# A change to a kernel

A Trainium2 kernel in Tile. Each change is traced through the code before it is run; then its result is given, and at the end why.

## The inputs

From the reference program:

~~~python
D_MODEL = 1024
BATCH = 1
SEQ = 256
DEPTH = 1
PLE_DIM = 256
HEAD_DIM = 64
D_MIX = D_MODEL
SB_HEADS = D_MIX // 2 // HEAD_DIM
RET_HEADS = D_MIX // 2 // HEAD_DIM
SB_WIDTH = SB_HEADS * HEAD_DIM
RET_WIDTH = RET_HEADS * HEAD_DIM
D_IN = 3 * SB_WIDTH + 4 * RET_WIDTH
Q_BLOCK = 128
RET_CHUNK = 128
ROPE_BASE = 10000.0
N_EXPERTS = 32
TOP_K = 4
D_EXPERT = D_MODEL
SWIGLU_LIMIT = 7.0
SWIGLU_ALPHA = 1.702
MOE_BLOCK = 128
EPS = 1e-6
DEPTH_2 = 2
CHUNK = 64
N_MIXERS = 2
N_LAYERS_A = (DEPTH_2 + 1) // 2
N_LAYERS_B = DEPTH_2 // 2
SGU_BLOCK = 128
SGU_WIDTH = 2 * D_MODEL
SGU_GROUPS = 16
SGU_GROUP_DIM = SGU_WIDTH // SGU_GROUPS
RWKV_HEAD_DIM = 64
RWKV_HEADS = D_MODEL // RWKV_HEAD_DIM
DECAY_LORA = 64
AAA_LORA = 64
MV_LORA = 32
GATE_LORA = 128
FFN_HIDDEN = 4 * D_MODEL
RMS_EPS = 1e-6
LN_EPS = 1e-5
GN_EPS = 64e-5
_drawn_inputs = setup_inputs
def setup_inputs(seed=0):
    out = dict(first_inputs(seed))
    for name, value in second_inputs(seed + 1).items():
        if name != "x":
            out[name + "_2"] = value
    return out
def setup_inputs(seed=0):
    import zlib
    import numpy as np
    out = dict(_drawn_inputs(seed))
    spreads = {}
    factors = {'sb_q_gain': 3.634,
     'sb_k_gain': 2.885,
     'b_up_gate': 5.627,
     'b_down': 6.476,
     'g_ple_norm': 8.0,
     'sgu_b_in_2': 6.988,
     'sgu_ln_g_2': 5.258,
     'sgu_ln_b_2': 8.0,
     'rwkv_w_lora_a_2': 8.0,
     'rwkv_w_lora_b_2': 8.0,
     'rwkv_a0_2': 7.311,
     'rwkv_k_k_2': 29.043,
     'rwkv_k_a_2': 5.419,
     'rwkv_ln_g_2': 6.317,
     'rwkv_ln_b_2': 28.106}
    for name, (base, spread) in spreads.items():
        noise = np.random.default_rng([zlib.crc32(name.encode()), seed]).standard_normal(out[name].shape)
        drawn = base * np.exp(spread * noise) if base else spread * noise
        out[name] = __import__('jax').numpy.asarray(drawn.astype(out[name].dtype))
    for name, factor in factors.items():
        out[name] = (out[name] * factor).astype(out[name].dtype)
    return out
~~~

## The kernel

This version passes the check below. Parts that the changes do not touch are left out, as marked.

~~~python
from contextlib import ExitStack
from itertools import chain
import numpy as np
import concourse.bass as bass
import concourse.tile as tile
from concourse import mybir
F32 = mybir.dt.float32
F32R = mybir.dt.float32r
BF16 = mybir.dt.bfloat16
I32 = mybir.dt.int32
U32 = mybir.dt.uint32
AF = mybir.ActivationFunctionType
ALU = mybir.AluOpType
AX = mybir.AxisListType
S = 256
D = 1024
KD = D // 128
# ... lines 18 to 24 left out
LOOK = 2
# ... lines 26 to 81 left out
    strict, incl, one = q[:, None] < q[None, :], q[:, None] <= q[None, :], np.ones((64, 64))
# ... lines 83 to 95 left out
    out, at = {}, 0
# ... lines 97 to 107 left out
class Net:
    def __init__(self, tc, ctx, a):
# ... lines 110 to 113 left out
        self.small = ctx.enter_context(tc.tile_pool(name="small", bufs=2))
# ... lines 115 to 159 left out
    def get(self):
        _, v, room = self.live.pop(0)
# ... lines 162 to 174 left out
    def split(self, src, pool, tag, bufs, engine=None):
        shape = [128] + list(src.shape[1:])
        hi = pool.tile(shape, F32R, tag=tag + "h", name=tag + "h", bufs=bufs)
        lo = pool.tile(shape, F32R, tag=tag + "l", name=tag + "l", bufs=bufs)
        return self.split_to(src, hi, lo, engine)
    def split_to(self, src, hi, lo, engine=None):
        nc = self.nc
        nc.scalar.activation(out=hi, in_=src, func=AF.Copy)
        (engine or nc.vector).tensor_tensor(lo, src, hi.bitcast(F32), op=ALU.subtract)
        return hi, lo
    def fill(self, engine=None):
        while self.gp and len(self.grans) < LOOK and self.live and self.live[0][0] in "TW":
            self.fill_one(engine)
    def fill_one(self, engine=None, parts=1):
        shape = self.next_half().shape
        hi, lo = (self.gp.tile(list(shape), F32R, tag=t, name=t, bufs=LOOK + 1) for t in ("gh", "gl"))
        self.fill_to(hi, lo, engine, parts)
    def next_half(self):
        kind, w, _ = self.live[0]
# ... lines 194 to 197 left out
    def fill_to(self, hi, lo, engine=None, parts=1):
# ... lines 199 to 215 left out
    def granules(self, ctx, side="right"):
        if self.gp:
            return
        self.gp = ctx.enter_context(self.tc.tile_pool(name="gran", bufs=1, side=side))
# ... lines 220 to 224 left out
    def mm3(self, out, stat, mov, first, last):
        mm = self.nc.tensor.matmul
        mm(out, stat[0], mov[0], start=first, stop=False)
        mm(out, stat[0], mov[1], start=False, stop=False)
        mm(out, stat[1], mov[0], start=False, stop=last)
    def bank(self, tag, bufs, shape=(128, 512)):
        return self.ps.tile(list(shape), F32, tag=tag, name=tag, bufs=bufs)
    def acc(self):
        return self.bank("acc", 4)
# ... lines 234 to 248 left out
    def col(self, name):
        o, n = self.coff[name]
        return self.ct[:, o : o + n]
# ... lines 252 to 254 left out
    def load_tables(self, n, pool, engine=None, more=0):
        at, width = offsets([(name, v.shape[1]) for name, v in const_tables()[n].items()])
        t = pool.tile([128, width + more], F32, name=f"tab{n}")
        (engine or self.nc.scalar).dma_start(out=t, in_=self.a[f"consts{n}"])
# ... lines 259 to 261 left out
    def tab(self, name):
        return self.tabs[name]
# ... lines 264 to 289 left out
    def factors(self, rs=None, rstd=None):
# ... lines 291 to 293 left out
            rs = self.small.tile([128, NT], F32, tag="rs", name="rs")
# ... lines 295 to 318 left out
    def turn(self, x, n):
        banks = [self.ms(), self.ms()] if n else [self.tp(), self.tp()]
# ... lines 321 to 326 left out
    def turned(self, banks, n, evac, between=None):
# ... lines 328 to 334 left out
    def halves_T(self, x, evac, between=None):
        banks, self.ahead = self.ahead or self.turn(x, 0), None
# ... lines 337 to 340 left out
        def late(meanwhile=lambda: None):
            banks = self.turn(x, 1)
# ... lines 343 to 345 left out
    def to_T3(self, x, gain, pool, between=None):
        nc = self.nc
        hi = pool.tile([128, KD, S], F32R, tag="xTh", name="xTh")
        lo = pool.tile([128, KD, S], F32R, tag="xTl", name="xTl")
# ... lines 350 to 353 left out
    def proj_T(self, get, nk, finish, begun=None, then=None, by_token=False):
        pp = {(t, c): self.acc() for c in range(2) for t in range(NT)}
# ... lines 356 to 379 left out
    def chunk_T(self, x, after={}):
        pp = [self.acc() for t in range(NT)]
# ... lines 382 to 390 left out
    def chunk_W(self, x, finish, after={}):
        pp = [self.acc() for m in range(4)]
        for k0 in range(0, KD, 4):
            for m0 in range(0, 4, 2):
                w = self.gran()
                order = [(m, kk) for m in range(2) for kk in range(4)] if k0 else [(m, kk) for kk in range(4) for m in range(2)]
                for m, kk in order:
                    k = k0 + kk
                    self.mm3(pp[m0 + m][:, :S], [v[:, kk, m * 128 : (m + 1) * 128] for v in w], [v[:, k] for v in x], k == 0, k == KD - 1)
                if k0:
                    for m in range(2):
                        finish(m0 + m, pp[m0 + m][:, :S])
                n = k0 // 2 + m0 // 2
                if n in after:
                    after[n]()
    def chunk_raw(self, x, finish, after={}):
        pp = [self.acc() for m in range(4)]
        for k0 in range(0, KD, 4):
            w = self.get()
            for m0 in range(0, 4, 2):
                order = [(m, kk) for m in range(2) for kk in range(4)] if k0 else [(m, kk) for kk in range(4) for m in range(2)]
                for m, kk in order:
                    k, ms = k0 + kk, slice((m0 + m) * 128, (m0 + m + 1) * 128)
                    self.nc.tensor.matmul(pp[m0 + m][:, :S], w[:, kk, ms], x[:, k], start=k == 0, stop=k == KD - 1)
                if m0:
                    self.free()
                if k0:
                    for m in range(2):
                        finish(m0 + m, pp[m0 + m][:, :S])
                n = k0 // 2 + m0 // 2
# ... lines 421 to 448 left out
    def mixers(self, x, xs, room, begin, moe_consts):
        with ExitStack() as ctx, ExitStack() as early:
            self.granules(ctx, "left")
            mr = ctx.enter_context(self.tc.tile_pool(name="mxr", bufs=1))
            mp = early.enter_context(self.tc.tile_pool(name="mx", bufs=1, side="right"))
            def done():
                early.close()
                self.extend(room.enter_context(self.tc.tile_pool(name="more", bufs=1, side="right")), MORE)
# ... lines 457 to 463 left out
    def rope_tables(self, mp, pos_i, rope):
# ... lines 465 to 469 left out
        for t in range(NT):
            nc.vector.tensor_scalar(ang[:, 0, t], self.tab("inv_freq"), pos[:, t : t + 1], None, op0=ALU.mult)
# ... lines 472 to 491 left out
        for nm, gname in (("rq", "rq_gain"), ("rk", "rk_gain")):
            tab = mp.tile([128, 2, NT, 64], F32, name="rope" + nm)
            for half in range(2):
                for i in range(2):
                    src = half if i == 0 else 1 - half
                    g = self.row(gname)[:, src * 32 : src * 32 + 32].unsqueeze(1).to_broadcast([128, NT, 32])
                    nc.vector.scalar_tensor_tensor(
                        tab[:, i, :, half * 32 : half * 32 + 32], sc[:, 1 - i], -1.0 if i and not half else 1.0, g, op0=ALU.mult, op1=ALU.mult
                    )
            rope[nm] = tab
            yield
    def _mixers(self, x, xs, mp, mr, done, begin, moe_consts):
        nc = self.nc
        H, HD = 8, 64
        ident = self.tab("ident")
# ... lines 507 to 513 left out
        nc.vector.tensor_scalar(sbq, self.col("sbq"), 0.125, None, op0=ALU.mult)
        self.load_rows()
        pos_i = self.load_positions(mp)
        xT, late = self.to_T3(x, self.col("g_mix"), mr, lambda: self.fill_one(parts=2))
        rgT = mr.tile([128, 4, S], F32, name="rgT")
        raws, psum, T, V, rope = {}, {}, {}, {}, {}
        def chunk(nm):
            pp = psum[nm] = [self.acc() for t in range(NT)]
# ... lines 522 to 528 left out
        def heads(nm):
# ... lines 530 to 532 left out
            for t in range(NT):
# ... lines 534 to 536 left out
                nc.scalar.activation(out=flat(raw[:, t]), in_=pp[t], func=AF.Copy, scale=rs_x[:, t : t + 1])
# ... lines 538 to 540 left out
            if nm[0] == "r":
                nc.vector.tensor_tensor(rs, rs, self.tab(nm + "_dec"), op=ALU.mult)
# ... lines 543 to 545 left out
            if nm[0] == "r":
                rot = mp.tile([128, NT, H, HD], F32, name="rot", tag="raw", bufs=3)
                tab = [rope[nm][:, i].unsqueeze(2).to_broadcast([128, NT, H, HD]) for i in range(2)]
                for t in range(NT):
                    tmp = mp.tile([128, H, HD], F32, name="tmp", tag="sq", bufs=3)
                    for half in range(2):
                        o, i = slice(half * 32, half * 32 + 32), slice(32 - half * 32, 64 - half * 32)
                        nc.gpsimd.tensor_tensor(tmp[:, :, o], raw[:, t, :, i], tab[1][:, t, :, o], op=ALU.mult)
                    nc.vector.tensor_tensor(rot[:, t], raw[:, t], tab[0][:, t], op=ALU.mult)
# ... lines 555 to 560 left out
        def heads_T(nm):
            raw = raws[nm]
            out = T[nm] = qT if nm[1] == "q" else mp.tile([128, 4, S], F32, name="kT", tag="kT")
            for pr in range(0, 4, 2):
# ... lines 565 to 569 left out
                if nm[1] == "q":
                    for h in range(2):
                        hs = slice(64 * h, 64 * h + 64)
                        o = out[hs, pr : pr + 2, h]
                        nc.scalar.activation(out=o, in_=p3[hs], func=AF.Copy, scale=sbq[hs] if nm == "aq" else 1.0)
                else:
                    nc.scalar.activation(out=out[:, pr : pr + 2], in_=p3, func=AF.Copy, scale=self.col("sbk") if nm == "ak" else 1.0)
                yield
        def values(nm):
            v = V[nm] = mp.tile([128, NT, 576], F32, name=nm)
            nc.gpsimd.memset(v[:, :, 512:], 0.0)
            for t in range(NT):
                nc.scalar.activation(out=v[:, t, :512], in_=psum[nm][t], func=AF.Copy, scale=rs_x[:, t : t + 1])
# ... lines 583 to 591 left out
        def sb_scores():
            for h in range(H):
                nc.vector.tensor_tensor(z[:, h], scores("a", h), self.tab("sbneg"), op=ALU.add)
# ... lines 595 to 597 left out
        def softplus():
# ... lines 599 to 601 left out
            for zf, sf in parts:
                nc.scalar.activation(out=sf, in_=sf, func=AF.Ln, bias=1.0)
                nc.vector.scalar_tensor_tensor(sf, zf, 0.0, sf, op0=ALU.max, op1=ALU.add)
                yield
        def sb_weights(h0):
            for h in range(h0, h0 + 4):
                p = self.ms()
                s = sp[h // 4][:, h % 4]
                nc.tensor.matmul(p[:, :384], self.tab("ge"), s, start=True, stop=False)
                nc.tensor.matmul(p[:, 128:256], self.tab("ones"), s[:, 256:384], start=False, stop=True)
# ... lines 612 to 614 left out
        def sb_values(pr0):
            av = V["av"]
            for pr in (pr0, pr0 + 1):
# ... lines 618 to 625 left out
                nc.scalar.activation(out=catT[:, pr], in_=p[:, :256], func=AF.Copy)
                yield
        def ret_scores(i):
            s = scs[i] = mp.tile([128, 4, 384], F32, name=f"scs{i}", tag=f"sp{i}")
            for h in range(4):
                nc.vector.tensor_tensor(s[:, h], scores("r", 4 * i + h), self.tab("retmask"), op=ALU.mult)
                yield
        def ret_values(t):
            for h0 in range(0, H, 4):
# ... lines 635 to 645 left out
                nc.scalar.activation(out=yb[:, t, h0 : h0 + 4], in_=p.rearrange("p (j d) -> p j d", j=4)[:, :, :64], func=AF.Copy)
                yield
        def gate(rsb):
            pp = [self.acc() for m in range(4)]
            for k0 in range(0, KD, 4):
                for m0 in range(0, 4, 2):
                    w = self.gran()
                    for m in range(m0, m0 + 2):
                        for kk in range(4):
                            k = k0 + kk
                            self.mm3(
                                pp[m][:, :S], [v[:, kk, (m - m0) * 128 : (m - m0 + 1) * 128] for v in w], [v[:, k] for v in xT],
# ... lines 658 to 662 left out
        def normed(t, engine=nc.vector):
# ... lines 664 to 677 left out
        def yb_T():
            for pr in range(0, 4, 2):
# ... lines 680 to 683 left out
                for j in range(2):
                    o = catT[:, 4 + pr + j]
                    nc.scalar.activation(
                        out=o, in_=pt[:, j * S : (j + 1) * S], func=AF.Identity, scale=self.col("gn_g")[:, pr + j : pr + j + 1],
                        bias=self.col("gn_b")[:, pr + j : pr + j + 1],
# ... lines 689 to 721 left out
        after = normed(1, nc.gpsimd)
# ... lines 723 to 735 left out
    def route(self, x, mp, tp_):
        nc = self.nc
        hT = tp_.tile([128, KD, S], F32, name="mhT", tag="mhT")
        rs = mp.tile([128, NT], F32, name="mrs")
# ... lines 740 to 746 left out
        sums = tp_.tile([128, NT], F32, name="sums")
        hot = tp_.tile([128, NT, 4, EXP], F32, name="hot")
        wr = self.wr.rearrange("p k e -> p (k e)")
        banks = [self.acc() for t in range(NT)]
        def evac(k, p):
            g = self.col("g_ffn")[:, k : k + 1]
            if k % 2:
                nc.scalar.activation(out=hT[:, k], in_=p, func=AF.Copy, scale=g)
            else:
                nc.vector.tensor_scalar(hT[:, k], p, g, None, op0=ALU.mult)
        def logits(t, n):
            for k in range(4 * n, 4 * n + 4):
                nc.tensor.matmul(
                    banks[t][:, :128], hT[:, k, t * 128 : (t + 1) * 128], wr[:, k * EXP : k * EXP + 128], start=k == 0, stop=k == KD - 1
# ... lines 761 to 764 left out
        iota = self.tab("iota")[:, :EXP].unsqueeze(1).to_broadcast([128, 4, EXP])
        def chosen(t):
            logits(t, 1)
            nc.vector.scalar_tensor_tensor(lg[:, t], banks[t][:, :EXP], rs[:, t : t + 1], self.row("b_router"), op0=ALU.mult, op1=ALU.add)
# ... lines 769 to 776 left out
        self.expert_biases(tp_.tile([128, NT, D], F32, name="bias", tag="mhT"))
# ... lines 778 to 801 left out
    def down_biases(self, x, gates, pool):
# ... lines 803 to 805 left out
        for t in range(NT):
            nc.tensor.transpose(p[:EXP, t * 128 : (t + 1) * 128], gates[:, t], self.tab("ident"))
        nc.scalar.activation(out=gT, in_=p[:EXP, :S], func=AF.Copy)
# ... lines 809 to 816 left out
    def moe_consts(self, res):
# ... lines 818 to 823 left out
        nc.gpsimd.tensor_copy(self.lt16, self.tab("lt"))
# ... lines 825 to 827 left out
        nc.gpsimd.tensor_copy(self.sel16, self.tab("sel")[:96])
# ... lines 829 to 844 left out
    def onehot(self, slots, rs, engine=None):
        o = self.ma.tile([128, NT, 2, CAP], F32, name="oh", tag="oh")
        for i, (rank, e) in enumerate(slots):
            for t in range(NT):
                (engine or self.nc.gpsimd).tensor_scalar(
                    o[:, t, i], self.tab("slot"), rank[:, t, e : e + 1], rs[:, t : t + 1], op0=ALU.is_equal, op1=ALU.mult
                )
        return o.rearrange("p t i s -> p t (i s)")
    def gated_onehot(self, slots, gates, engine=None):
        g = self.ma.tile([128, NT, 2, CAP], F32, name="go", tag="go")
        for i, (rank, e) in enumerate(slots):
            for t in range(NT):
                (engine or self.nc.gpsimd).tensor_scalar(
                    g[:, t, i], self.tab("slot"), rank[:, t, e : e + 1], gates[:, t, e : e + 1], op0=ALU.is_equal, op1=ALU.mult
# ... lines 859 to 866 left out
    def gained(self, c, p, xeT):
        nc = self.nc
        k = 4 * c
        g = self.col("g_ffn")[:, k : k + 4]
# ... lines 871 to 881 left out
    def gather_late(self, o, xs, xeT):
        banks = [self.ms() for _ in range(2)]
        for c, p in enumerate(banks):
            self.gathered(c, p, o, xs)
            yield
        for c, p in enumerate(banks):
            self.gained(c, p, xeT)
    def gate_T(self, go, goT):
        nc = self.nc
        p = self.tp()
        for t in range(NT):
            nc.tensor.transpose(p[:, t * 128 : (t + 1) * 128], go[:, t], self.tab("ident"))
        nc.scalar.activation(out=goT, in_=p[:, :S], func=AF.Copy)
# ... lines 895 to 897 left out
    def up(self, sel, xeT, pieces, between=(), behind=None, at=None, gap=()):
        nc = self.nc
        between = iter(between)
        banks = [self.acc() for _ in range(4)]
        for k in range(KD):
            w = next(pieces)
            for n, p in enumerate(banks):
# ... lines 905 to 910 left out
            elif k == at:
                for _ in between:
                    pass
        for _ in between:
# ... lines 915 to 918 left out
        for n, p in enumerate(banks):
# ... lines 920 to 925 left out
        def gated(c):
            g, l = (self.mp.tile([128, 256], F32, name=t, tag=t, bufs=2) for t in "gl")
            o = h[:, c : c + 256]
            half = slice(c % 512, c % 512 + 256)
            nc.vector.tensor_scalar(g, banks[c // 512][:, half], 7.0, None, op0=ALU.min)
            nc.scalar.activation(out=o, in_=g, func=AF.Sigmoid, scale=1.702)
            yield
            nc.vector.tensor_scalar(l, banks[2 + c // 512][:, half], 7.0, -7.0, op0=ALU.min, op1=ALU.max)
# ... lines 934 to 938 left out
        def turned(k, n):
            p = self.tp()
            for j in range(n):
                nc.tensor.transpose(p[:, j * 128 : (j + 1) * 128], hs[:, (k + j) // 2, (k + j) % 2], self.tab("ident"))
            nc.scalar.activation(out=hT[:, k : k + n].rearrange("p j s -> p (j s)"), in_=p[:, : n * 128], func=AF.Copy)
# ... lines 944 to 955 left out
        for _ in gap:
            pass
        return hT, {2: lambda: turned(4, 4)}
    def down(self, h, pieces):
        nc = self.nc
        hT, rest = h
        banks = [self.acc() for _ in range(2)]
        for k in range(KD):
# ... lines 964 to 967 left out
            for c, p in enumerate(banks):
# ... lines 969 to 975 left out
        for c, p in enumerate(banks):
            nc.scalar.activation(out=y[:, c * 512 : (c + 1) * 512], in_=p, func=AF.Copy)
        return y
    def down_last(self, x, h, pieces, goT):
# ... lines 980 to 982 left out
        more = self.combine(x, y, goT)
        for c in range(2):
            p = self.acc()
# ... lines 986 to 1001 left out
            if not c:
                nc.scalar.activation(out=o, in_=p, func=AF.Copy)
        next(pieces)
        self.later(lambda: nc.scalar.activation(out=o, in_=p, func=AF.Copy))
        self.later(lambda: self.fill_one(parts=2))
        for _ in range(2):
# ... lines 1008 to 1017 left out
    def moe(self, x, xs, room, opened, aside={}):
        nc, tc, a = self.nc, self.tc, self.a
        with ExitStack() as c:
# ... lines 1021 to 1026 left out
            m0 = first.enter_context(tc.tile_pool(name="moe0", bufs=1))
            steps = self.route(x, m1, m0)
# ... lines 1029 to 1034 left out
            self.up_biases(m1, m0)
            def behind():
                first.close()
                self.mp = ctx.enter_context(tc.tile_pool(name="moe", bufs=1))
# ... lines 1039 to 1043 left out
            for e in range(0, EXP, 2):
                between = [more] if e else [(None,), gather, self.down_biases(x, gates, m0), self.gate_T(go, goT)]
                gap = ()
                if e == MIDDLE:
                    for _ in more:
# ... lines 1049 to 1069 left out
    def pair_pieces(self, last):
# ... lines 1071 to 1079 left out
        if last:
            for _ in range(8):
# ... lines 1082 to 1085 left out
    def overflow(self, x, xs, rank, gates, rs):
        nc, tc, a = self.nc, self.tc, self.a
        most = nc.values_load(self.most, min_val=0, max_val=S)
        with tc.If(most > CAP):
            with tc.tile_pool(name="ovf", bufs=1) as op, tc.For_i(0, EXP, 1) as e:
# ... lines 1091 to 1109 left out
                for base in range(CAP, S, 2 * CAP):
# ... lines 1111 to 1118 left out
                    for _ in chain(self.gather(self.onehot(slots, rs), xs, xeT), self.gate_T(self.gated_onehot(slots, ge), goT)):
                        pass
                    for _ in self.combine(x, self.down(self.up([se, se], xeT, ps), ps), goT):
                        pass
    def ple_ahead(self, pool):
        nc, tc, a = self.nc, self.tc, self.a
        self.pe = pool.tile([128, NT, D], F32, name="pe")
        with tc.tile_pool(name="plea", bufs=1) as pp:
# ... lines 1127 to 1129 left out
            for k in range(2):
                for t in range(NT):
                    nc.tensor.transpose(pt[:, (k * NT + t) * 128 :][:, :128], p[:, t, k * 128 : (k + 1) * 128], self.tab("ident"))
# ... lines 1133 to 1144 left out
    def ple(self, x):
        nc, tc, a = self.nc, self.tc, self.a
        with ExitStack() as ctx:
            xT, late = self.to_T3(x, self.col("g_ple"), self.xp)
# ... lines 1149 to 1152 left out
            def finish(t, c, b):
                cs = slice(c * 512, (c + 1) * 512)
                o = gate[:, t, cs]
                nc.scalar.activation(out=o, in_=b, func=AF.Sigmoid, scale=rs[:, t : t + 1])
# ... lines 1157 to 1198 left out
    def sgu_consts(self, res):
# ... lines 1200 to 1202 left out
        with tc.tile_pool(name="sguw", bufs=1) as sp:
# ... lines 1204 to 1211 left out
            for g in range(0, 16, 4):
                p = self.tp()
                for j in range(4):
                    nc.tensor.transpose(p[:, j * 128 : (j + 1) * 128], ws[:, g + j], self.tab("ident"))
                nc.vector.tensor_copy(flat(self.wsT, g), p)
            for g in range(0, 16, 4):
                p = self.ms()
                nc.tensor.matmul(p[0:1], self.tab("ones")[:, 0:1], flat(self.wsT, g), start=True, stop=True)
                nc.scalar.activation(out=flat(rhs[0:1], g), in_=p[0:1], func=AF.Copy)
            for g in range(0, 16, 4):
# ... lines 1222 to 1224 left out
                nc.scalar.activation(out=flat(self.se, g), in_=p, func=AF.Copy)
# ... lines 1226 to 1231 left out
    def sgu(self, x):
        nc, tc, a = self.nc, self.tc, self.a
        with ExitStack() as ctx:
            sp = ctx.enter_context(tc.tile_pool(name="sgu", bufs=1))
            self.granules(ctx)
            xT, late = self.to_T3(x, self.col("nmix")[:, 0:8], self.xp)
            self.fill()
            rs = self.small.tile([128, NT], F32, tag="rs", name="rs")
# ... lines 1240 to 1252 left out
            for c in range(4):
# ... lines 1254 to 1257 left out
                after = {1 + 2 * t: lambda c=c, t=t, p=p: values(c, t, p) for t, p in enumerate(pp)}
# ... lines 1259 to 1269 left out
            def finish(n):
                def f(m, p):
# ... lines 1272 to 1274 left out
                    nc.scalar.activation(out=u[:, m], in_=z, func=AF.Gelu, bias=self.col("sgu_bu")[:, m : m + 1])
# ... lines 1276 to 1278 left out
            def gated(g):
# ... lines 1280 to 1283 left out
                nc.vector.scalar_tensor_tensor(
                    s, p[:, :S].rearrange("p (t i) -> p t i", t=NT), self.col("sgu_g")[:, g : g + 1],
# ... lines 1286 to 1301 left out
    def _rwkv(self, x, rp, gc, ctx):
        nc, tc, a = self.nc, self.tc, self.a
        NCH, C, HP = 4, 64, 8
        ident = self.tab("ident")
        small, col = self.small, self.col
        mm = nc.tensor.matmul
# ... lines 1308 to 1311 left out
        self.load_tables(2, rp, nc.sync)
        sel = self.tab("sel64")
        ar = rp.tile([128, 2, HP, S], F32, name="ar")
        kz = rp.tile([128, 16, 3, C], F32, name="kz", tag="kz")
        sg = rp.tile([128, S], F32, name="sg")
        pc = rp.tile([128, HP, NCH], F32, name="pc")
        bon = rp.tile([128, NCH, 8], F32, name="bon")
        bonus = rp.tile([128, HP, 2], F32, name="bonus")
        ka1 = rp.tile([128, HP], F32, name="ka1")
        kk, r = ar[:, 0], ar[:, 1]
        kzm = kz.rearrange("p (m c) b t -> p m c b t", c=NCH)
        k2 = lambda m, n=None: kzm[:, m % 4 if n is None else slice(m % 4, m % 4 + n), :, 2 * (m // 4)]
        by_c = lambda v: v.rearrange("p (c t) -> p c t", c=NCH)
        keyed = lambda m, c: kz[:, m % 4 * NCH + c, m // 4 : m // 4 + 2].rearrange("p b t -> p (b t)")
        tiles = [self.scratch() for _ in range(7)]
        view = lambda t: t.rearrange("p (m s) -> p m s", m=HP)
        kka, pinv, cum = (view(t) for t in tiles[:3])
        xk, xr, xv = (view(t) for t in tiles[3:6])
        rm2 = right.enter_context(tc.tile_pool(name="rm2", bufs=1, side="right"))
        rm = left.enter_context(tc.tile_pool(name="rm", bufs=1))
        self.load_tables(3, rm, nc.sync)
        la = rm.tile([128, KD, 128], F32, name="la")
# ... lines 1334 to 1340 stand in the diff
        for o, wa, wb in ((0, "rwkv_w_lora_a_2", "rwkv_w_lora_b_2"), (64, "rwkv_a_lora_a_2", "rwkv_a_lora_b_2")):
            nc.sync.dma_start(out=la[:, :, o : o + 64], in_=a[wa][0].rearrange("(k p) n -> p k n", p=128))
            nc.sync.dma_start(out=lb[o : o + 64], in_=a[wb][0])
        nc.sync.dma_start(out=gla, in_=a["rwkv_g_lora_a_2"][0].rearrange("(k p) n -> p k n", p=128))
        nc.gpsimd.memset(hT[:, :, 0:1], 0.0)
        mu = col("mu")
        rs = self.factors()
        xn = tiles[2].rearrange("p (t d) -> p t d", t=NT)
        for n in range(2):
            ns = slice(n * 512, n * 512 + 512)
            for t in range(NT):
                nc.vector.tensor_scalar(xn[:, t, ns], x[:, t, ns], rs[:, t : t + 1], None, op0=ALU.mult)
        def mixed(i, k, o):
            nc.vector.scalar_tensor_tensor(o[:, k], xx[:, k], mu[:, i * 8 + k : i * 8 + k + 1], hT[:, k, 1:], op0=ALU.mult, op1=ALU.add)
        def evac(k, p):
            nc.scalar.activation(out=hT[:, k, 1:], in_=p, func=AF.Copy, scale=col("nmix")[:, 8 + k : 9 + k])
            nc.gpsimd.tensor_tensor(xx[:, k], hT[:, k, :S], hT[:, k, 1:], op=ALU.subtract)
            if k > 0:
                mixed(1, k - 1, xk)
        banks = [self.turn(xn, n) for n in range(2)]
        for n in range(2):
            self.turned(banks[n], n, evac)
        mixed(1, KD - 1, xk)
        nc.gpsimd.tensor_copy(kz[:, :, 1], sel.unsqueeze(1).to_broadcast([128, 16, C]))
        nc.vector.tensor_scalar(ka1, col("k_a"), -1.0, 1.0, op0=ALU.mult, op1=ALU.add)
# ... lines 1366 to 1372 stand in the diff
                    lam[:, :, o : o + 64], la[:, :, o : o + 64], mu[:, i * 8 : i * 8 + 8].unsqueeze(2).to_broadcast([128, KD, 64]), op=ALU.mult
                )
        def gate_mix(k):
            nc.scalar.activation(out=xg[:, k], in_=xx[:, k], func=AF.Copy, scale=mu[:, 40 + k : 41 + k])
            nc.gpsimd.tensor_tensor(xg[:, k], xg[:, k], hT[:, k, 1:], op=ALU.add)
        def lora_a():
            p = self.ms()
            for k in range(KD):
                mm(p[:, :S], la[:, k], hT[:, k, 1:], start=k == 0, stop=False)
# ... lines 1382 to 1392 stand in the diff
        def gate_a():
            p = self.ms()
            for k in range(KD):
                mm(p[:, :S], gla[:, k], xg[:, k], start=k == 0, stop=k == KD - 1)
            normalize(6)
            nc.scalar.activation(out=sg, in_=p[:, :S], func=AF.Sigmoid)
        def decays(m0):
            e5 = float(np.exp(-0.5))
            cf, pf = (v[:, m0 : m0 + 4].rearrange("p m s -> p (m s)") for v in (cum, pinv))
            nc.scalar.activation(out=pf, in_=cf, func=AF.Exp, scale=e5)
            nc.scalar.activation(out=cf, in_=cf, func=AF.Exp, scale=-e5)
            nc.gpsimd.tensor_copy(pc[:, m0 : m0 + 4], cum[:, m0 : m0 + 4].rearrange("p m (c t) -> p m c t", c=NCH)[:, :, :, C - 1])
        squares = {}
        def key(m, p):
            if m % 2 == 0:
                squares[m] = rm2.tile([128, 2, S], F32, name="sqk", tag="sqk", bufs=4)
            nc.scalar.activation(out=kk[:, m], in_=p, func=AF.Copy, scale=col("k_k")[:, m : m + 1])
            nc.scalar.activation(out=squares[m - m % 2][:, m % 2], in_=p, func=AF.Square, scale=col("k_k")[:, m : m + 1])
            nc.scalar.activation(out=k2(m), in_=by_c(p), func=AF.Copy)
        def normalize(m):
            q = self.tp()
            mm(q, self.tab("bones"), squares[m].rearrange("p a s -> p (a s)"), start=True, stop=True)
            n = rm2.tile([128, 2, S], F32, name="nrm", tag="nrm", bufs=2)
            nf = n.rearrange("p a s -> p (a s)")
            nc.scalar.activation(out=nf, in_=q, func=AF.Sqrt)
# ... lines 1418 to 1420 left out
        def adapt(m):
            f = small.tile([128, S], F32, tag="junk", name="kf", bufs=1) if m % 2 else rb.tile([128, S], F32, tag="kf", name="kf")
            if m < 4:
                nc.vector.tensor_scalar(f, kka[:, m], col("k_a")[:, m : m + 1], ka1[:, m : m + 1], op0=ALU.mult, op1=ALU.add)
            else:
                nc.scalar.activation(out=f, in_=kka[:, m], func=AF.Identity, scale=col("k_a")[:, m : m + 1], bias=ka1[:, m : m + 1])
            nc.vector.tensor_tensor(k2(m), k2(m), by_c(f), op=ALU.mult)
        def keys(m):
            if m >= 4:
                adapt(m)
            nc.vector.tensor_tensor(k2(m), k2(m), by_c(pinv[:, m]), op=ALU.mult)
            (nc.vector if m > 4 else nc.gpsimd).tensor_tensor(kka[:, m], kka[:, m], kk[:, m], op=ALU.mult)
            o, before = (v[:, m].rearrange("p (c t) -> p c t", c=NCH) for v in (kk, cum))
            nc.gpsimd.tensor_tensor(o[:, :, 1:], o[:, :, 1:], before[:, :, : C - 1], op=ALU.mult)
        def recept(m, p):
            nc.vector.tensor_tensor(r[:, m], p, cum[:, m], op=ALU.mult)
        def half(n, f):
            return lambda m, p: f(4 * n + m, p)
        def each(f, *args):
            for v in args:
                f(v)
        def mix_r(i):
            each(lambda k: mixed(0, k, xr), 2 * i, 2 * i + 1)
        self.chunk_raw(xk, half(0, key), {0: lambda: mix_r(0), 1: lambda: (mix_r(1), scaled_lora()), 2: lambda: mix_r(2), 3: lambda: mix_r(3)})
        lora_a()
        self.chunk_raw(
            xk, half(1, key),
            {
                i: lambda i=i: (each(gate_mix, *range(3 * i, min(3 * i + 3, KD))), each(lambda k: mixed(2, k, xv), 2 * i, 2 * i + 1), i == 1 and normalize(2))
                for i in range(4)
            },
        )
        normalize(4)
        gate_a()
        right.close()
        for m in range(HP):
            lora_b(m)
        left.close()
        rb = left.enter_context(tc.tile_pool(name="rb", bufs=1))
        E = rb.tile([128, NCH, HP, 128], F32, name="E")
        bB = rb.tile([128, NCH - 1, HP, 128], F32, name="bB")
        blk = [rb.tile([128, HP, 2, C], F32, name=f"blk{i}") for i in range(4)]
        heads = lambda t, m: t[:, m].rearrange("p h s -> p (h s)")
        def carry(c):
            dpc = rb.tile([128, HP, 128], F32, name="dpc", tag="dpc")
            nc.gpsimd.tensor_tensor(
                dpc, ident.unsqueeze(1).to_broadcast([128, HP, 128]), pc[:, :, c : c + 1].to_broadcast([128, HP, 128]), op=ALU.mult
            )
            return dpc
        def inputs_b(c):
            cs, bb = slice(c * C, (c + 1) * C), blk[c]
            for h in range(2):
                hs = slice(64 * h, 64 * h + 64)
                (nc.vector if c < 2 else nc.gpsimd).tensor_tensor(bb[hs, :, h], kka[hs, :, cs], pinv[hs, :, cs], op=ALU.mult)
        def inputs_a(c):
            cs, ba = slice(c * C, (c + 1) * C), blk[c]
            for h in range(2):
                hs = slice(64 * h, 64 * h + 64)
                nc.scalar.activation(out=ba[hs, :, h], in_=kk[hs, :, cs], func=AF.Copy)
        def scores(c):
            cs, bb = slice(c * C, (c + 1) * C), blk[c]
            for m0 in range(0, HP, 4):
                q = self.acc()
                for j in range(4):
                    mm(q[:, j * 128 : (j + 1) * 128], heads(bb, m0 + j), ar[:, :, m0 + j, cs], start=True, stop=True)
                nc.vector.tensor_tensor(
                    E[:, c, m0 : m0 + 4], q.rearrange("p (j x) -> p j x", j=4),
                    self.tab("m_st").unsqueeze(1).to_broadcast([128, 4, 128]), op=ALU.mult,
                )
        def outgoing(c, dpc):
            for m0 in range(0, HP, 4):
                q = self.acc()
                for j in range(4):
                    mm(q[:, j * 128 : (j + 1) * 128], heads(blk[c], m0 + j), dpc[:, m0 + j], start=True, stop=True)
                nc.scalar.activation(out=bB[:, c, m0 : m0 + 4], in_=q.rearrange("p (j x) -> p j x", j=4), func=AF.Copy)
        def right_sides(c):
            ba = blk[c]
            for g in range(2):
                q = self.tp()
                for j in range(4):
                    mm(q[:, j * 128 : (j + 1) * 128], heads(ba, 4 * g + j), keyed(4 * g + j, c), start=True, stop=True)
                Rg = R[c // 2][:, 4 * g : 4 * g + 4, c % 2]
                nc.scalar.activation(out=Rg, in_=q.rearrange("p (j x) -> p j x", j=4), func=AF.Copy)
            if c < 2:
                masked(c)
        def masked(c):
            for g in range(2):
                Rg = R[c // 2][:, 4 * g : 4 * g + 4, c % 2]
                nc.gpsimd.tensor_tensor(Rg, Rg, self.tab(f"m_r{g}").unsqueeze(1).to_broadcast([128, 4, 128]), op=ALU.mult)
        def clear(i):
            nc.gpsimd.memset(blk[i], 0.0)
        def carry_early(c):
            t = rb.tile([128, HP, 128], F32, name="dpc", tag="dpc")
            for m in range(HP):
                nc.scalar.activation(out=t[:, m], in_=ident, func=AF.Copy, scale=pc[:, m, c : c + 1])
# ... lines 1516 to 1527 left out
        R = [t.rearrange("p (n c x) -> p n c x", n=HP, c=2) for t in self.renew(2)]
# ... lines 1529 to 1538 left out
        bL = rb2.tile([128, HP, 2, C], F32, name="bL")
        tmp = rb.tile([128, 256], F32, tag="kf", name="itmp")
        nc.gpsimd.memset(tiles[2][:, 1024:], 0.0)
        def inverses():
# ... lines 1543 to 1547 left out
            for qs in (slice(32, 64), slice(96, 128)):
# ... lines 1549 to 1561 left out
            for c0, c1 in ((0, 1), (1, NCH)):
                for q in range(4):
                    qs, ns = slice(32 * q, 32 * q + 32), slice(c0 * HP, c1 * HP)
                    o, v = bG[qs, ns, 32 * q : 32 * q + 32], T[qs, ns]
                    if q % 2:
                        nc.scalar.activation(out=o, in_=v, func=AF.Copy)
# ... lines 1568 to 1580 left out
        def gate_b(c):
            q = self.ms()
            for g in range(2):
                mm(q[g * 64 : g * 64 + 64], sg[:, c * C : (c + 1) * C], glb[:, g * 512 : (g + 1) * 512], start=True, stop=True)
            nc.scalar.activation(out=G[:, c], in_=q, func=AF.Copy)
# ... lines 1586 to 1590 left out
        def factors(i):
            f = rk[i]
            for j in range(2):
                for t in range(NT):
                    o = t * 16 + (2 * i + j) * 2
                    mm(pb[:, o : o + 2], f[:, j, t * 128 : (t + 1) * 128], bonus[:, 2 * i + j], start=True, stop=True)
# ... lines 1597 to 1605 left out
        def inputs(c):
            cs = slice(c * C, (c + 1) * C)
            br, be = blk[c % 2], blk[2 + c % 2]
            copy = nc.vector.tensor_copy if c else lambda out, in_: nc.scalar.activation(out=out, in_=in_, func=AF.Copy)
            for h in range(2):
                hs, h3 = slice(64 * h, 64 * h + 64), slice(64 * h, 64 * h + 32)
                copy(out=bL[h3, :, h, 32:64], in_=E[h3, c, :, 32:64])
            for h in range(2):
                hs = slice(64 * h, 64 * h + 64)
                copy(out=be[hs, :, h], in_=E[hs, c, :, 64:128])
                nc.scalar.activation(out=br[hs, :, h], in_=r[hs, :, cs], func=AF.Copy)
        inputs(0)
        dpc0 = carry_early(0)
        pv = [[self.acc() for g in range(2)] for t in range(NT)]
        def values():
            for k in range(KD):
# ... lines 1622 to 1624 left out
                for t in range(NT):
                    for g in range(2):
                        mm(
# ... lines 1628 to 1640 left out
        def values_out():
            for c in range(NCH):
                cs = slice(c % 2 * 64, c % 2 * 64 + 64)
                for g in range(2):
                    gs = slice(64 * g, 64 * g + 64)
                    nc.scalar.activation(out=vx[g][gs, c], in_=pv[c // 2][g][cs], func=AF.Copy)
# ... lines 1647 to 1650 left out
        for i, src in enumerate(("rwkv_ln_g_2", "rwkv_ln_b_2")):
# ... lines 1652 to 1656 left out
        def gated(c):
            for g in range(2):
                gs = slice(64 * g, 64 * g + 64)
# ... lines 1660 to 1670 left out
        def maps(c):
# ... lines 1672 to 1675 left out
            def solve(g):
                q = self.acc() if c else self.tp()
                for j in range(4):
                    m = 4 * g + j
                    mm(q[:, j * 128 : (j + 1) * 128], bG[:, c * HP + m], R[c // 2][:, m, c % 2], start=True, stop=True)
                U[g] = rc.tile([128, 4, 128], F32, name="U", tag="U", bufs=2)
                nc.scalar.activation(out=U[g], in_=q.rearrange("p (j x) -> p j x", j=4), func=AF.Copy)
            def update(g):
                Rg = R[c // 2][:, 4 * g : 4 * g + 4, c % 2]
                q = self.acc() if c else self.ms()
                for j in range(4):
                    mm(q[:, j * 128 : (j + 1) * 128], heads(bL, 4 * g + j), U[g][:, j], start=True, stop=True)
                nc.vector.tensor_tensor(Rg, q.rearrange("p (j x) -> p j x", j=4), Rg, op=ALU.subtract)
            def total(g, j0):
                if j0 == 0:
                    M3[c, g] = rc.tile([128, 4, 2, 2, C], F32, name="M3", tag="M3", bufs=4)
                q = self.acc()
                for j in range(2):
                    m = 4 * g + j0 + j
                    for half in range(1 if last else 2):
                        o = q[:, j * 256 + half * 128 :][:, :128]
                        m1, m2 = (dpc[:, m], bB[:, c, m]) if half else (heads(br, m), heads(be, m))
                        mm(o, keyed(m, c), m1, start=True, stop=False)
                        mm(o, U[g][:, j0 + j], m2, start=False, stop=True)
                q5 = q.rearrange("p (j x h t) -> p j x h t", j=2, x=2, h=2)
                o = M3[c, g]
                for j in range(2):
                    nc.vector.tensor_tensor(
                        o[:, j0 + j, :, g], q5[:, j, 0], self.tab(f"m_y{g}").unsqueeze(1).to_broadcast([128, 2, C]), op=ALU.mult
                    )
                    if not last:
                        nc.scalar.activation(out=o[:, j0 + j, :, 1 - g], in_=q5[:, j, 1], func=AF.Copy)
# ... lines 1708 to 1715 left out
        def recur(c):
            for j0 in (0, 2):
                for g in range(2):
                    ty, tk = slice(64 * g, 64 * g + 64), slice(64 - 64 * g, 128 - 64 * g)
                    q = self.ms()
                    for j in range(4):
# ... lines 1722 to 1725 left out
                        if c < NCH - 1:
                            mm(o, st.rearrange("p x t -> p (x t)"), mv, start=True, stop=True)
                        else:
                            mm(o[ty], st[:, g], mv, start=True, stop=True)
# ... lines 1730 to 1733 left out
                    nc.scalar.activation(out=f4(Y[ty, c]), in_=q4[ty], func=AF.Copy)
                    yield
        def normed(c, engine=nc.vector):
# ... lines 1737 to 1754 left out
        def turned(c):
# ... lines 1756 to 1759 left out
            for g in range(2):
                nc.scalar.activation(out=yT[:, 4 * g : 4 * g + 4, c * C : (c + 1) * C], in_=p4[:, g], func=AF.Copy)
# ... lines 1762 to 1769 left out
        for _ in range(2):
            next(first)
        for _ in range(4):
# ... lines 1773 to 1786 left out
        before = normed(c - 1, engine=nc.gpsimd)
# ... lines 1788 to 1794 left out
        def operand(k, t, engine=None):
            ts = slice(t * 128, t * 128 + 128)
# ... lines 1797 to 1805 left out
        w = [self.grans.pop(0) for _ in range(ahead)]
# ... lines 1807 to 1821 left out
    def together(self, *streams):
        steps = []
        for j, (n, _, *first) in enumerate(streams):
            first = first[0] if first else 0
            steps += [(first + (1 - first) * i / n, j) for i in range(n)]
        for _, j in sorted(steps):
# ... lines 1828 to 1831 left out
    def final(self, x, scale, out):
# ... lines 1833 to 1836 left out
        rs = self.small.tile([128, NT], F32, tag="rs", name="rs")
        e = self.small.tile([128, 1], F32, tag="sqrt", name="e")
        nc.gpsimd.memset(e, -0.5)
        def scaled(t, c, engine):
            o = x[:, t, c * 512 : (c + 1) * 512]
            if engine is nc.scalar:
                engine.activation(out=o, in_=o, func=AF.Copy, scale=rs[:, t : t + 1])
# ... lines 1844 to 1848 left out
        def finish(t, c, p):
            cs = slice(c * 512, (c + 1) * 512)
# ... lines 1851 to 1875 left out
def raw(pieces):
    return [("raw", ap) for _, ap in pieces]
# ... lines 1878 to 1915 left out
def network(tc, a, out):
    with ExitStack() as ctx, tc.manual_schedule():
        net = Net(tc, ctx, a)
        x = net.res.tile([128, NT, D], F32, name="x")
        def load_x(c):
            cs = slice(c * 512, (c + 1) * 512)
# ... lines 1922 to 1925 left out
        with ExitStack() as gc:
            with ExitStack() as c:
# ... lines 1928 to 1940 left out
                net.ffn(x, net.col("nffn")[:, 0:8])
            net.rwkv(x, gc)
            with tc.tile_pool(name="fin", bufs=1) as fp:
                net.final_gain(fp)
                net.ffn(x, net.col("nffn")[:, 8:16], lambda x, scale: net.final(x, scale, out))
# ... lines 1946 to 1960 left out
~~~

## The check

Each version is built for the chip and then run in the instruction-level simulator with its race detector on. The run must end, and the outputs must be finite and agree with the reference within bounds. A version can fail by a data race, a semaphore race, a deadlock, NaN or inf, wrong values, a read of memory that it has not written, or a refusal by the build. The simulator fills memory that was never written with NaN and refuses most reads of bytes that still belong to an earlier tile. Tile gives a tile its slot at its first write; tiles of one tag take their slots in the order in which the code first writes them, while other ready work may be reordered; a deadlock over slots is found when the kernel is built.

## Change 1, to the kernel above

~~~diff
--- before.py
+++ after.py
@@ -1334,7 +1334,7 @@
         lam = rm.tile([128, KD, 128], F32, name="lam")
         lb = rm.tile([128, D], F32, name="lb")
         gla = rm.tile([128, KD, 128], F32, name="gla")
-        lo = rm.tile([128, 2 * S], F32, name="lo")
+        lo = rm.tile([128, S], F32, name="lo")
         hT = rm.tile([128, KD, S + 1], F32, name="rhT")
         xx = rm.tile([128, KD, S], F32, name="xx")
         xg = rm.tile([128, KD, S], F32, name="xg")
@@ -1366,7 +1366,6 @@
         nc.vector.tensor_tensor(
             bonus, self.tab("bsel").unsqueeze(1).to_broadcast([128, HP, 2]), col("r_k").unsqueeze(2).to_broadcast([128, HP, 2]), op=ALU.mult
         )
-        nc.gpsimd.memset(lo, 0.0)
         def scaled_lora():
             for o, i in ((0, 3), (64, 4)):
                 nc.gpsimd.tensor_tensor(
@@ -1382,11 +1381,13 @@
             normalize(0)
             for k in range(KD):
                 mm(p[:, :S], lam[:, k], xx[:, k], start=False, stop=k == KD - 1)
-            nc.scalar.activation(out=lo[64:128, S:], in_=p[64:128, :S], func=AF.Copy)
-            nc.scalar.activation(out=lo[0:64, :S], in_=p[0:64, :S], func=AF.Tanh)
+            nc.scalar.activation(out=lo[64:128], in_=p[64:128, :S], func=AF.Copy)
+            nc.scalar.activation(out=lo[0:64], in_=p[0:64, :S], func=AF.Tanh)
         def lora_b(m):
             p = self.acc()
-            mm(p, lb[:, m * 128 : (m + 1) * 128], lo, start=True, stop=True)
+            for i in range(2):
+                rs = slice(64 * i, 64 * i + 64)
+                mm(p[:, i * S : (i + 1) * S], lb[rs, m * 128 : (m + 1) * 128], lo[rs], start=True, stop=True)
             nc.scalar.activation(out=cum[:, m], in_=p[:, :S], func=AF.Sigmoid, bias=col("w0")[:, m : m + 1])
             nc.scalar.activation(out=kka[:, m], in_=p[:, S:], func=AF.Sigmoid, bias=col("a0")[:, m : m + 1])
             nc.vector.tensor_tensor_scan(cum[:, m], self.tab("reset"), cum[:, m], 0.0, ALU.mult, ALU.add)
~~~

### Trace

1. The hunks, in order.
- Hunk 1: `lo` in pool `rm` shrinks from [128, 512] to [128, 256] fp32.
- Hunk 2: `nc.gpsimd.memset(lo, 0.0)` is removed.
- Hunk 3a: in `lora_a`, the two ScalarE writes go to `lo[64:128]` and `lo[0:64]`, columns 0:256.
- Hunk 3b: in `lora_b`, one K=128, N=512 matmul becomes two K=64, N=256 matmuls into `p[:, 0:256]` and `p[:, 256:512]` of one `self.acc()` tile, each with `start=True, stop=True`. A local name `rs` appears.

2. Space. `lo` drops from 2048 to 1024 bytes per partition. PSUM use stays at one `acc` tile per call, [128, 512] fp32, one 2 KiB bank, 4 slots. Nothing grows.

3. Is any byte of `lo` read unwritten without the memset? `out=lo[64:128], in_=p[64:128, :S]` writes [64, 256], and `out=lo[0:64], in_=p[0:64, :S]` writes [64, 256]. Together they cover all 128 partitions and 256 columns. `lora_a()` is called before `for m in range(HP): lora_b(m)`, so each `lo[rs]` read has a writer under the same name.

4. What goes with the memset? The edges memset to the two activations, and memset to the matmul reads. The first write of `lo` is now the Copy activation. The remaining read-after-write edges, ScalarE to TensorE, are drawn by Tile from the accesses to `lo`. The GpSimd neighbours, the `kz` copy and `scaled_lora`, never touch `lo`.

5. Is the arithmetic kept? The loads put `lb[0:64]` = w_lora_b and `lb[64:128]` = a_lora_b (`out=lb[o : o + 64]`, o = 0, 64). Before, `lo[:, :S]` held tanh rows 0:64 over zeros, and `lo[:, S:]` held zeros over rows 64:128. So `p[:, :S]` = `lb[0:64].T @ tanh`, and `p[:, S:]` = `lb[64:128].T @ copy`. After: i=0 gives `lb[0:64, ms].T @ lo[0:64]` into columns 0:256, i=1 gives `lb[64:128, ms].T @ lo[64:128]` into columns 256:512. For m=0, 4, 7 the `lb` columns are 0:128, 512:640, 896:1024, inside D=1024. The sums are the same, less the zero terms.

6. Does `rs = slice(...)` overwrite `rs = self.factors()`? The assignment stands inside `lora_b` with no `nonlocal`, so it is local; the outer `rs` keeps its tile.

7. Are the operands legal? Both SBUF operands start at partition 0 (i=0) or 64 (i=1). The Trainium skill, "TensorE: Matmul & The Clock Gate", states that the row position follows the start partition of `lhsT` and `rhs`, at 0/32/64/96. i=0 sits at row 0, i=1 at row 64; the output starts at PSUM partition 0 with M=128. Shapes [64,128] and [64,256] give [128,256], within one bank. Legal, but the two matmuls use different row tiles.

8. Does the second `start=True` spoil the first result? The Trainium skill, "PSUM — Partial Sum Buffer", states that a first matmul clears the written-bits of the whole bank on its quadrants, not the data. The i=0 group has ended at `stop=True`, and no later matmul adds to columns 0:256. The Sigmoid into `cum[:, m]` reads intact data, unless the writes collide.

9. Can the two writes meet in one bank? `p` is one bank: i=0 writes bytes 0:1024, i=1 bytes 1024:2048, both on all four quadrants since M=128. The same PSUM page states that different row tiles must not access one bank at the same time, that software must synchronise them, and that such writes to one bank and quadrant raised the collision error at 4 or more fp32 columns; here there are 256. The TensorE page has matmuls starting and ending in program order, yet overlapping when their row groups differ. Program order is therefore not exclusion.

10. Does anything separate them? The two `mm` calls are consecutive on TensorE, with no instruction between. Their columns are disjoint, so neither has a data dependency on the other. Tile serialises same-bank pairs of two engines, but gives two TensorE instructions queue order only. The i=1 matmul waits on `lb`, `lo[64:128]` and the slot, none of which involves completion of i=0. The pair is unordered at m=0 and again for m=1 to 7, in slots rotating over 4.

11. The readers. Both Sigmoid reads of `p` are on ScalarE, and Tile orders them against both TensorE writes to that bank. `tensor_tensor_scan` is unchanged. No slot count or tag changes, so no new deadlock over slots arises.

12. Weighing. Space, coverage, values and operands close. One fault remains, present on every schedule: two row tiles, 0 and 64, write one PSUM bank with queue order only, first at `lora_b(0)`. A builder check could refuse the pattern earlier, but no printed line shows one. The forecast is a PSUM bank conflict reported as a data race.

Verdict before the run: it fails with a data race (chance of passing: 17 in 100).

### Result

The version failed with a data race.

~~~text
PsumBankConflict: PSUM bank conflict (core 0): PE WRITE(acc_9892) and the earlier PE WRITE(acc_9892) both use PSUM bank 2, partitions 0-31, and nothing orders them: the earlier instruction is PE instruction #5201 and engine PE is only synchronized with PE instructions through #5190. PSUM collision: two Tensor Engine matmuls from different row tiles (stationary operands at SBUF partitions 0 and 64, tiling mode 64x128) write the same PSUM bank quadrant (partitions 0-127 and 0-127) without ordering. The PE array runs different row tiles of one tiling mode concurrently; on trn2 this is NRT error 1004 (PSUM_COLLISION) at 4 or more fp32 columns per matmul and silently wrong sums at 1-2 columns.
Prior Instruction I-9893 :  PE Matmult wait:S[DMAHW5_49]>=976 out=[dt.float32@acc_9892_set:[[512, 128], [1, 256]]] in=[dt.float32@lo_9620_set:[[256, 64], [1, 256]], dt.float32@lb_9618_set:[[1024, 64], [1, 128]]] start_tensor_calc=True stop_tensor_calc=True tile_size=(64, 128) tile_position=(0, 0)  update:S[PE_49]++1
Current Instruction I-9894 :  PE Matmult wait:S[DMAHW7_49]>=976 out=[dt.float32@acc_9892_set+256:[[512, 128], [1, 256]]] in=[dt.float32@lo_9620_set+16384:[[256, 64], [1, 256]], dt.float32@lb_9618_set+65536:[[1024, 64], [1, 128]]] start_tensor_calc=True stop_tensor_calc=True tile_size=(64, 128) tile_position=(64, 0)  update:S[PE_49]++1
~~~

## Trying a fix

Steps 9, 10 and 12 found it: I-9893 at `tile_position=(0, 0)` and I-9894 at `(64, 0)` both write `acc_9892` in bank 2, while PE instruction #5201 is ordered only through #5190. A repair can give each row tile its own bank, keeping the two K=64 matmuls.

~~~diff
--- before.py
+++ after.py
@@ -1385,10 +1385,10 @@
             nc.scalar.activation(out=lo[0:64], in_=p[0:64, :S], func=AF.Tanh)
         def lora_b(m):
-            p = self.acc()
+            pp = [self.acc() for i in range(2)]
             for i in range(2):
                 rs = slice(64 * i, 64 * i + 64)
-                mm(p[:, i * S : (i + 1) * S], lb[rs, m * 128 : (m + 1) * 128], lo[rs], start=True, stop=True)
-            nc.scalar.activation(out=cum[:, m], in_=p[:, :S], func=AF.Sigmoid, bias=col("w0")[:, m : m + 1])
-            nc.scalar.activation(out=kka[:, m], in_=p[:, S:], func=AF.Sigmoid, bias=col("a0")[:, m : m + 1])
+                mm(pp[i][:, :S], lb[rs, m * 128 : (m + 1) * 128], lo[rs], start=True, stop=True)
+            nc.scalar.activation(out=cum[:, m], in_=pp[0][:, :S], func=AF.Sigmoid, bias=col("w0")[:, m : m + 1])
+            nc.scalar.activation(out=kka[:, m], in_=pp[1][:, :S], func=AF.Sigmoid, bias=col("a0")[:, m : m + 1])
             nc.vector.tensor_tensor_scan(cum[:, m], self.tab("reset"), cum[:, m], 0.0, ALU.mult, ALU.add)
         def gate_a():
~~~

Two live `acc` tiles never share a bank, so the row tiles at 0 and 64 write apart. Each call takes two of the four `acc` slots; both are freed by its Sigmoid reads, so a later call that reuses a bank waits for ScalarE, which waited for the earlier matmul. No space is added. The remaining risk is a fault after `lora_b` that the early stop hid, which looks small because `cum` and `kka` keep their values. Chance of passing: 92 in 100.

The patched version passed the check.

The run confirms that a bank per row tile closes the conflict and that no second fault that the check reports hid behind it; the patched version was not run on a chip. The number #5190 in the message is how far PE was synchronized with its own instructions, so #5201, the earlier matmul, was not covered. A bank per row tile is not the only repair: the second matmul could instead wait for the completion of the first, which was not tried. The patch cures the fault: the K=64 matmuls stay, with the small `lo` and no memset. It gives up half of each bank and a second `acc` slot per call, so two calls, not four, fit in the four slots.

## Why change 1 failed

The deciding rule is stated by the message and by the Trainium skill, "PSUM — Partial Sum Buffer": different row tiles of one tiling mode must not write one bank quadrant without synchronisation. Before the change, a single K=128 matmul over the zero-padded `lo` protected these lines, with one writer per bank. By the same page, a chip would raise error 1004 where such writes overlap in time at this width.

The trace in hindsight. Steps 9 and 10 decided it, and they hold. The doubt of step 12, that a builder check might refuse the pattern first, is settled: the kernel was built and the simulator reported the conflict. The message fixes the trip: the `lb` operands stand at offsets 0 and 65536 = 64 × 1024, both column 0, so m = 0 and the call is `lora_b(0)`, as step 12 said. The size of `acc` rests on the printed `bank` default (128, 512). The Tile ordering of step 11 is assumed in the trace, and no printed message contradicts it. The patched version keeps the small `lo`, the missing memset and the local `rs`, and its pass agrees with steps 3 to 6 in the simulator.

To carry over. When matmuls use different row tiles, as two K=64 matmuls with operands that start at partitions 0 and 64 do, check which PSUM bank and quadrants each one writes. Within one bank and quadrant, disjoint columns do not separate two row tiles of one tiling mode; give each such row tile its own PSUM tile, or make the second matmul wait for the completion of the first.
